# A change to a kernel

A Trainium2 kernel in Tile. Each change is traced through the code before it is run; then its result is given, and at the end why.

## The inputs

From the reference program:

~~~python
D_MODEL = 2048
BATCH = 1
SEQ = 1024
DEPTH = 1
CTX_LEN = 256
GRID_W = 64
N_DIR = 2
D_MIX = D_MODEL
SSD_WIDTH = D_MIX // 2
GDN_WIDTH = D_MIX - SSD_WIDTH
SSD_HEAD_DIM = 64
SSD_HEADS = SSD_WIDTH // SSD_HEAD_DIM
SSD_GROUPS = 2
SSD_HEADS_PER_GROUP = SSD_HEADS // SSD_GROUPS
SSD_STATE = 128
SSD_CONV_DIM = SSD_WIDTH + 2 * SSD_GROUPS * SSD_STATE
GDN_HEAD_DIM = 128
GDN_HEADS = GDN_WIDTH // GDN_HEAD_DIM
GDN_CONV_DIM = 3 * GDN_WIDTH
CONV_K = 5
CHUNK = 128
EPS = 1e-6
OFF_XBC = D_MIX
OFF_DT = OFF_XBC + SSD_CONV_DIM
OFF_QKV = OFF_DT + N_DIR * SSD_HEADS
OFF_BETA = OFF_QKV + GDN_CONV_DIM
OFF_ALPHA = OFF_BETA + N_DIR * GDN_HEADS
IN_DIM = OFF_ALPHA + N_DIR * GDN_HEADS
kernel_name = 'hybrid_ssd_gdn_prefix_dit'
_drawn_inputs = setup_inputs
def setup_inputs(seed: int = 0) -> dict:
    key = jax.random.key(seed)
    ks = jax.random.split(key, 20)
    f32 = jnp.float32
    def nrm(k, shape, s):
        return jax.random.normal(k, shape, f32) * s
    return {
        'x': nrm(ks[0], (BATCH, SEQ, D_MODEL), 1.0),
        'c': nrm(ks[1], (BATCH, D_MODEL), 1.0),
        'ctx': nrm(ks[2], (BATCH, CTX_LEN, D_MODEL), 1.0),
        'c_ctx': nrm(ks[3], (D_MODEL,), 1.0),
        'w_ada': nrm(ks[4], (DEPTH, D_MODEL, 3 * D_MODEL), 0.5 * D_MODEL ** -0.5),
        'b_ada': nrm(ks[5], (DEPTH, 3 * D_MODEL), 0.01),
        'pre_norm_w': 1.0 + nrm(ks[6], (DEPTH, D_MODEL), 0.05),
        'post_norm_w': 1.0 + nrm(ks[7], (DEPTH, D_MODEL), 0.05),
        'w_in': nrm(ks[8], (DEPTH, D_MODEL, IN_DIM), D_MODEL ** -0.5),
        'conv_ssd_w': nrm(ks[9], (DEPTH, CONV_K, SSD_CONV_DIM), CONV_K ** -0.5),
        'conv_ssd_b': nrm(ks[10], (DEPTH, SSD_CONV_DIM), 0.02),
        'conv_gdn_w': nrm(ks[11], (DEPTH, CONV_K, GDN_CONV_DIM), CONV_K ** -0.5),
        'ssd_a_log': jnp.log(jax.random.uniform(ks[12], (DEPTH, N_DIR, SSD_HEADS), f32, 1.0, 16.0)),
        'ssd_dt_bias': _dt_bias_init(ks[13], (DEPTH, N_DIR, SSD_HEADS)),
        'ssd_d': 1.0 + nrm(ks[14], (DEPTH, SSD_HEADS), 0.1),
        'ssd_norm_w': 1.0 + nrm(ks[15], (DEPTH, SSD_WIDTH), 0.05),
        'gdn_a_log': jnp.log(jax.random.uniform(ks[16], (DEPTH, N_DIR, GDN_HEADS), f32, 1.0, 16.0)),
        'gdn_dt_bias': _dt_bias_init(ks[17], (DEPTH, N_DIR, GDN_HEADS)),
        'gdn_norm_w': 1.0 + nrm(ks[18], (DEPTH, GDN_HEAD_DIM), 0.05),
        'w_out': nrm(ks[19], (DEPTH, D_MIX, D_MODEL), D_MIX ** -0.5),
    }
def setup_inputs(seed=0):
    import zlib
    import numpy as np
    out = dict(_drawn_inputs(seed))
    spreads = {}
    factors = {'ctx': 5.364,
     'c_ctx': 7.95,
     'b_ada': 4.902,
     'post_norm_w': 3.73,
     'conv_ssd_b': 7.994,
     'ssd_d': 4.766,
     'ssd_norm_w': 4.248,
     'gdn_norm_w': 7.333}
    for name, (base, spread) in spreads.items():
        noise = np.random.default_rng([zlib.crc32(name.encode()), seed]).standard_normal(out[name].shape)
        drawn = base * np.exp(spread * noise) if base else spread * noise
        out[name] = jnp.asarray(drawn.astype(out[name].dtype))
    for name, factor in factors.items():
        out[name] = (out[name] * factor).astype(out[name].dtype)
    return out
~~~

## The kernel

This version passes the check below. Parts that the changes do not touch are left out, as marked.

~~~python
from contextlib import ExitStack
import concourse.bass as bass
import concourse.tile as tile
from concourse import mybir
from concourse._compat import with_exitstack
F32 = mybir.dt.float32
F32R = mybir.dt.float32r
F16 = mybir.dt.float16
I32 = mybir.dt.int32
AF = mybir.ActivationFunctionType
ALU = mybir.AluOpType
P = 128
DM = 2048
KB = DM // P
KH = KB // 2
NL = 1024
NC = 256
T = NL + NC
NCH = T // P
NLC = NL // P
# ... lines 21 to 26 stand in the diff
EXP_BITS = 0x7F800000
OFF_XBC = 2048
OFF_DT = 3584
OFF_QKV = 3616
OFF_BETA = 6688
class Layer:
    def __init__(self, ctx, tc, a, out):
        self.ctx, self.tc, self.nc, self.a, self.out = ctx, tc, tc.nc, a, out
        self.pool = lambda name, bufs=1, **kw: ctx.enter_context(tc.tile_pool(name=name, bufs=bufs, **kw))
        self.const = self.pool("const")
        self.phase_pool = None
        self.psum = self.pool("psum", bufs=1, space=bass.MemoryType.PSUM)
        self.dram = self.pool("dram", space=bass.MemoryType.DRAM)
        self.ncopy = 0
    def phase(self, **tags):
        if self.phase_pool is not None:
            self.phase_pool.close()
        self.phase_pool = ExitStack()
        self.phase_tags = tags
        self.psm = self.phase_pool.enter_context(self.tc.tile_pool(name="psm", bufs=1, space=bass.MemoryType.PSUM,
                                                                   reuse_waits="tile"))
    def ps(self, tag="m"):
        return self.psm.tile([P, 512], F32, tag=tag, name="ps_" + tag, bufs=self.phase_tags[tag])
    def psd(self):
        return self.psum.tile([P, 512], F32, tag="d", name="ps_d", bufs=2)
    def pss(self):
        return self.psum.tile([P, 512], F32, tag="s", name="ps_s", bufs=1)
    def c(self, shape, name):
        return self.const.tile(shape, F32, tag=name, name=name)
    def m(self, shape, name):
        return self.mix.tile(shape, F32, tag=name, name=name)
    def transpose(self, out, in_):
        n = in_.shape[0]
        self.nc.tensor.transpose(out=out, in_=in_, identity=self.ident[:n, :n])
# ... lines 61 to 65 left out
        self.mneg = self.m([P, 2, P], "mneg")
# ... lines 67 to 78 left out
        self.ysq = self.c([P, 9], "ysq")
# ... lines 80 to 98 left out
    def inverse_of(self, pool, a, b):
        t = pool.tile([P, 1], F32, tag="inv", name="inv", bufs=6)
# ... lines 101 to 103 left out
    def params(self):
        nc, a = self.nc, self.a
        ld = self.ctx_start.enter_context(self.tc.tile_pool(name="ld", bufs=1, side="right"))
        r1 = ld.tile([112, P], F32, tag="r1", name="r1")
        r2 = ld.tile([81, P], F32, tag="r2", name="r2")
        r3 = ld.tile([120, P], F32, tag="r3", name="r3")
        rd = ld.tile([8, 2], F32, tag="rd", name="rd")
        rd2 = ld.tile([8, 2, 64], F32, tag="rd2", name="rd2")
# ... lines 112 to 119 left out
        q(out=r2[72:80], in_=a["ssd_norm_w"].rearrange("o (k p) -> (o k) p", p=P))
        q(out=r2[80:81], in_=a["gdn_norm_w"])
        q(out=r3, in_=a["conv_gdn_w"].rearrange("o t (k p) -> (o t k) p", p=P))
        q(out=rd, in_=a["ssd_d"].rearrange("o (b h) -> (o b) h", h=2))
        tn = ld.tile([32, P], F32, tag="tn", name="tn")
        nc.scalar.activation(out=tn, in_=r1[0:32], func=AF.Tanh, scale=0.5)
        nc.vector.scalar_tensor_tensor(out=tn, in0=tn, scalar=1.0, in1=r1[0:32], op0=ALU.add, op1=ALU.mult)
        nc.vector.tensor_scalar(out=r1[0:32], in0=tn, scalar1=0.5, scalar2=None, op0=ALU.mult)
        nc.vector.tensor_copy(out=rd2, in_=rd.unsqueeze(2).to_broadcast([8, 2, 64]))
        pt = self.ps()
        self.transpose(pt[:, 0:112], r1)
# ... lines 131 to 140 stand in the diff
        nc.gpsimd.memset(self.cw.bitcast(F32), 0.0)
        nc.vector.tensor_copy(out=self.cw[:, :, 0:4], in_=c4.bitcast(F32))
# ... lines 143 to 151 stand in the diff
        nc.vector.tensor_scalar(out=self.cw_ssd, in0=cols[:, 112:172], scalar1=0.5, scalar2=None, op0=ALU.mult)
        nc.vector.tensor_scalar(out=self.cb_ssd, in0=cols[:, 172:184], scalar1=0.5, scalar2=None, op0=ALU.mult)
        nc.vector.tensor_scalar(out=self.cw_gdn, in0=cols[:, 193:313], scalar1=0.5, scalar2=None, op0=ALU.mult)
    def ada_pool(self, st):
        return st.enter_context(self.tc.tile_pool(name="ada", bufs=2, side="right", reuse_waits="tile"))
    def start(self):
        nc, a = self.nc, self.a
        self.params()
        xs = ExitStack()
        ld = self.ada_pool(xs)
        xp = xs.enter_context(self.tc.tile_pool(name="xp", bufs=2, side="right"))
        U = self.U = self.utp.tile([P, KB, T], F32, tag="u", name="u")
        U16 = U.bitcast(F16)
        self.u16 = [[U16[:, k, i * T:(i + 1) * T] for k in range(KB)] for i in range(2)]
        self.x_tiles(xp)
        self.sh = self.st.tile([P, KB, 2], F32, tag="sh", name="sh", bufs=1)
        self.sc = self.st.tile([P, KB, 2], F32, tag="sc", name="sc", bufs=1)
# ... lines 169 to 171 left out
        for j2 in range(KB // 2):
            self.ada_block(ld, j2)
            for j in (2 * j2, 2 * j2 + 1):
                for m in zb:
                    for h in range(2):
                        nc.tensor.matmul(out=pz[m, h], lhsT=wt[m][j // KH][:, j % KH], rhs=U[:, j, h * 512:h * 512 + 512],
                                         start=(j == 0), stop=(j == KB - 1))
# ... lines 179 to 183 left out
    def u_split(self, ld):
        nc = self.nc
        ssq = ld.tile([P, 2], F32, tag="ssq", name="ssq", bufs=1)
        jk = ld.tile([P, KB * 2], F32, tag="jk", name="jk")
        for i, (src, f) in enumerate(((self.sc, (2.0 * DM) ** 0.5), (self.sh, 2.0 ** 0.5))):
            nc.scalar.activation(out=jk, in_=src.rearrange("p k s -> p (k s)"), func=AF.Square, scale=f * 1.01,
                                 accum_out=ssq[:, i:i + 1])
# ... lines 191 to 197 left out
    def x_tiles(self, ld):
        nc, a = self.nc, self.a
        for t in range(NCH):
# ... lines 201 to 203 left out
            ss = ld.tile([P, 4], F32, tag="ss", name="ss")
            r = ld.tile([P, 1], F32, tag="rx", name="rx")
            for g in range(4):
                jk = ld.tile([P, 512], F32, tag="jx", name="jx", bufs=1)
# ... lines 208 to 212 left out
            for g in range(4):
                pt = self.ps()
# ... lines 215 to 236 left out
    def gate_rows(self):
        st = ExitStack()
        ld = self.ada_pool(st)
# ... lines 240 to 248 left out
    def ada_block(self, ld, j2):
        nc = self.nc
        pt = self.pss()
        for i in range(2):
# ... lines 253 to 256 left out
            for q in range(2):
                self.transpose(pt[:, (2 * q + i) * 4:(2 * q + i) * 4 + 4], row[:, q * P:(q + 1) * P])
        pc = ld.tile([P, 4, 4], F32, tag="pc", name="pc")
        nc.vector.tensor_copy(out=pc.rearrange("p a b -> p (a b)"), in_=pt[:, 0:16])
        for q in range(2):
            j = 2 * j2 + q
            sh, sc = self.sh[:, j], self.sc[:, j]
            nc.vector.scalar_tensor_tensor(out=sh, in0=pc[:, 2 * q, 0:2], scalar=self.b_ada[:, j:j + 1],
                                           in1=pc[:, 2 * q, 2:4], op0=ALU.add, op1=ALU.add)
            nc.vector.scalar_tensor_tensor(out=sc, in0=pc[:, 2 * q + 1, 0:2], scalar=self.b_ada[:, KB + j:KB + j + 1],
                                           in1=pc[:, 2 * q + 1, 2:4], op0=ALU.add, op1=ALU.add)
            nc.vector.tensor_scalar(out=sc, in0=sc, scalar1=1.0, scalar2=self.pre_w[:, j:j + 1],
                                    op0=ALU.add, op1=ALU.mult)
            for s, lo, n in ((0, 0, NL), (1, NL, NC)):
                u = self.U[:, j, lo:lo + n]
                nc.vector.tensor_scalar(out=u, in0=u, scalar1=sc[:, s:s + 1], scalar2=sh[:, s:s + 1],
                                        op0=ALU.mult, op1=ALU.add)
    def w_raw(self, col, n=P, spare=False):
        out = []
        for h in range(2):
            if spare:
                w = self.w16_tile().bitcast(F32).rearrange("p a k n -> p (a k n)").rearrange("p (k n) -> p k n", n=P)
            else:
                w = self.w_tile()
            w = w[:, :, 0:n]
            self.w_load(w, h, col, 0, n)
            out.append(w)
        return out
    def w_load(self, w, h, col, o, n):
        src = self.a["w_in"][0, h * KH * P:(h + 1) * KH * P, col:col + n]
        self.nc.sync.dma_start(out=w[:, :, o:o + n], in_=src.rearrange("(k p) n -> p k n", p=P))
# ... lines 288 to 294 stand in the diff
        ssq = self.wp.tile([P, 2], F32, tag="wsq", name="wsq", bufs=4)
        for h in range(2):
            nc.scalar.activation(out=w16[h][:, 0], in_=w[h], func=AF.Square, accum_out=ssq[:, h:h + 1])
        t = self.scale_of(self.wp, ssq, 2)
        for h in range(2):
            nc.scalar.activation(out=w16[h][:, 0], in_=w[h], func=AF.Copy, scale=t)
            nc.vector.scalar_tensor_tensor(out=w16[h][:, 1], in0=w[h], scalar=t, in1=w16[h][:, 0],
                                           op0=ALU.mult, op1=ALU.subtract)
        return w16, self.inverse_of(self.wp, t, self.us)
    def w_pair(self, col):
        if self.ahead is None:
            self.ahead = (col, self.split(self.w_raw(col)))
        assert self.ahead[0] == col
        w = self.ahead[1]
        self.ahead = None
        i = self.plan.index(col)
        if i + 1 < len(self.plan):
            n = self.plan[i + 1]
            self.ahead = (n, self.split(self.w_raw(n)))
        return w
    def products(self, ps, w16, k, lo, n):
        for i, (a, b) in enumerate(((0, 0), (0, 1), (1, 0))):
            self.nc.tensor.matmul(out=ps, lhsT=w16[k // KH][:, a, k % KH], rhs=self.u16[b][k][:, lo:lo + n],
                                  start=(k == 0 and i == 0), stop=(k == KB - 1 and i == 2))
    def group(self, w16, lo, n):
        ps = self.psd()[:, 0:n]
        for k in range(KB):
            self.products(ps, w16, k, lo, n)
        return ps
    def z_evac(self, m, h, ps, inv):
        nc = self.nc
        t = self.tmp.tile([P, 512], F32, tag="t", name="t")
        f = 0.5
        if inv is not None:
            f = self.wp.tile([P, 1], F32, tag="hinv", name="hinv", bufs=4)
            nc.vector.tensor_scalar(out=f, in0=inv, scalar1=0.5, scalar2=None, op0=ALU.mult)
        nc.scalar.activation(out=t, in_=ps, func=AF.Tanh, scale=f)
        nc.vector.scalar_tensor_tensor(out=t, in0=t, scalar=1.0, in1=ps, op0=ALU.add, op1=ALU.mult)
        nc.scalar.activation(out=t, in_=t, func=AF.Copy, scale=f)
        nc.sync.dma_start(out=self.zd[m][:, h * 512:h * 512 + 512], in_=t)
    def z_blocks(self, ms):
        wt = {m: self.split(self.w_raw(m * P)) for m in ms}
        pz = {(m, h): self.psd() if i == 0 else self.ps() for i, m in enumerate(ms) for h in range(2)}
        for k in range(KB):
# ... lines 339 to 341 left out
        for m in ms:
            for h in range(2):
                self.z_evac(m, h, pz[m, h], wt[m][1])
    def z_block(self, m):
        w, inv = self.w_pair(m * P)
        for h in range(2):
            self.z_evac(m, h, self.group(w, h * 512, 512), inv)
    def conv_block(self, col, taps, bias, ctx_too, pool=None):
        nc = self.nc
        w, inv = self.w_pair(col)
# ... lines 352 to 358 stand in the diff
            if bias is None:
                nc.scalar.activation(out=o, in_=ps, func=AF.Copy, scale=taps[2])
            else:
                nc.scalar.activation(out=o, in_=ps, func=AF.Identity, scale=taps[2], bias=bias)
            o3 = o.rearrange("p (r c) -> p r c", c=rl)
            p3 = ps.rearrange("p (r c) -> p r c", c=rl)
            for tap in (0, 1, 3, 4):
                s = tap - 2
                lo_o, hi_o = max(0, -s), rl - max(0, s)
                nc.vector.scalar_tensor_tensor(out=o3[:, :, lo_o:hi_o], in0=p3[:, :, lo_o + s:hi_o + s],
                                               scalar=taps[tap], in1=o3[:, :, lo_o:hi_o],
                                               op0=ALU.mult, op1=ALU.add)
            t = self.tmp.tile([P, 512], F32, tag="t", name="t")
            nc.scalar.activation(out=t[:, 0:n], in_=o, func=AF.Tanh)
            nc.vector.scalar_tensor_tensor(out=o, in0=t[:, 0:n], scalar=1.0, in1=o, op0=ALU.add, op1=ALU.mult)
        return d
    def ssd_block(self, b, ctx_too=True, pool=None):
        taps = self.cw_ssd[:, b::12]
        return self.conv_block(OFF_XBC + b * P, taps, self.cb_ssd[:, b:b + 1], ctx_too, pool)
    def gdn_block(self, b, ctx_too=True):
        taps = self.cw_gdn[:, b::24]
        return self.conv_block(OFF_QKV + b * P, taps, None, ctx_too)
    def gates(self):
        nc, a = self.nc, self.a
        st = ExitStack()
        ld = st.enter_context(self.tc.tile_pool(name="gt", bufs=1, side="right", reuse_waits="tile"))
        t_ = lambda shape, name: ld.tile(shape, F32, tag=name, name=name)
# ... lines 386 to 389 left out
        w16, inv = self.split(w, 64)
# ... lines 391 to 397 left out
        for g, n in ((0, 8), (8, 2)):
            pt = self.ps()
# ... lines 400 to 408 left out
        be = t_([P, NCH, 16], "be")
# ... lines 410 to 412 left out
        N = NCH * 48
# ... lines 414 to 430 left out
        nc.vector.scalar_tensor_tensor(out=x, in0=x, scalar=0.0, in1=p, op0=ALU.max, op1=ALU.add)
        la = t_([P, NCH, 48], "la")
        nc.vector.tensor_tensor(out=la, in0=x, in1=neg.unsqueeze(1).to_broadcast([P, NCH, 48]), op=ALU.mult)
        self.gr = self.dram.tile([48, T], F32, tag="gr", name="gr")
        for d in range(2):
            rows = t_([48, T], f"rows{d}")
            for g, n in ((0, 4), (4, 4), (8, 2)):
                pt = self.ps()
                for i in range(n):
                    nc.tensor.matmul(out=pt[0:48, i * P:(i + 1) * P], lhsT=la[:, g + i], rhs=self.mask[:, d],
                                     start=True, stop=True)
                nc.scalar.copy(out=rows[:, g * P:(g + n) * P], in_=pt[0:48, 0:n * P])
            for lo in (16 * d, 32 + 8 * d):
                n = 16 if lo < 32 else 8
                nc.sync.dma_start(out=self.gr[lo:lo + n], in_=rows[lo:lo + n])
        pf, pb, pt = self.ps(), self.ps(), self.ps()
        for c in range(NCH):
            o = slice(c * 48, (c + 1) * 48)
            nc.tensor.matmul(out=pf[:, o], lhsT=self.mask[:, 0], rhs=la[:, c], start=True, stop=True)
            nc.tensor.matmul(out=pb[:, o], lhsT=self.mask[:, 1], rhs=la[:, c], start=True, stop=True)
            nc.tensor.matmul(out=pt[:, o], lhsT=self.ones, rhs=la[:, c], start=True, stop=True)
        G = self.G = self.m([P, 48, NCH], "G")
        for d, src in ((0, pf), (1, pb)):
            for lo, n in ((16 * d, 16), (32 + 8 * d, 8)):
                nc.vector.tensor_copy(out=G[:, lo:lo + n, :],
                                      in_=src[:, 0:480].rearrange("p (c j) -> p j c", j=48)[:, lo:lo + n, :])
        tot = pt[:, 0:480].rearrange("p (c j) -> p j c", j=48)
        self.eG = self.m([P, 48, NCH], "eG")
        wE = t_([P, 48, NCH], "wEt")
        self.wE = self.m([P, 16, NCH], "wE")
# ... lines 461 to 467 stand in the diff
        nc.vector.tensor_copy(out=self.wE, in_=wE[:, 32:48])
# ... lines 469 to 483 stand in the diff
            nc.scalar.activation(out=sq[:, 0:n * P], in_=src[:, g * P:(g + n) * P], func=AF.Square)
            for c in range(n):
                nc.tensor.matmul(out=pn[:, o + g + c:o + g + c + 1], lhsT=sq[:, c * P:(c + 1) * P],
                                 rhs=self.ones[:, 0:1], start=True, stop=True)
        nc.vector.tensor_scalar(out=nrm[:, 0:18], in0=pn[:, 0:18], scalar1=EPS, scalar2=None, op0=ALU.add)
        self.pow_(inv[:, 0:18], nrm[:, 0:18], self.mhalf)
        kn = t_([P, NCH], "kn")
        self.pow_(kn, nrm[:, 0:NCH], self.phalf)
# ... lines 492 to 535 stand in the diff
        Q = 2 * NCH
        ft = t_([P, NCH, 32], "ft")
        d1 = self.dram.tile([Q, 4, 32, 32], F32, tag="d1", name="d1", bufs=2)
        d2 = self.dram.tile([Q, 4, 32, 32], F32, tag="d2", name="d2", bufs=2)
        for b in range(4):
            s = slice(32 * b, 32 * b + 32)
# ... lines 542 to 557 stand in the diff
        nc.sync.dma_start(out=xc, in_=d2.rearrange("q b j i -> (b j) q i"))
        xt = t_([P, Q, 32], "xt")
        nc.vector.transpose(out=xt, in_=xc)
        f, g = slice(0, NCH), slice(NCH, Q)
        et = t_([P, NCH, 64], "et")
        for b in range(4):
            s = slice(32 * b, 32 * b + 32)
# ... lines 565 to 576 stand in the diff
        D = (xt[:, f], xc[:, g])
        DT = (xc[:, f], xt[:, g])
        for c in range(NCH):
            for d, r, s in pairs:
# ... lines 581 to 586 stand in the diff
            for d, r, s in (pairs[0], pairs[3]):
                nc.tensor.matmul(out=v3(p3)[B(s), c], lhsT=D[d][B(s), c], rhs=vt[B(s), c], start=True, stop=True)
        for d, r, s in pairs:
            nc.vector.tensor_copy(out=A[B(r), d, :, B(s)], in_=v3(pm)[B(r)])
        for d, r, s in (pairs[0], pairs[3]):
            o = 0 if d == 0 else 32
            nc.vector.tensor_copy(out=et[B(s), :, o:o + 32], in_=v3(p3)[B(s)])
        H = lambda b: slice(64 * b, 64 * b + 64)
        vt2 = t_([P, NCH, 64], "xc")
        for g0 in range(0, NCH, 5):
            pv = self.ps()
            p4 = pv[:, 0:320].rearrange("p (c i) -> p c i", i=64)
            for i in range(5):
                c = g0 + i
                for d, r, s in ((0, 0, 1), (1, 1, 0)):
                    nc.tensor.matmul(out=p4[H(s), i], lhsT=A[H(r), d, c, H(s)], rhs=et[H(r), c], start=True, stop=True)
            nc.scalar.copy(out=vt2[:, g0:g0 + 5], in_=p4)
            pm = self.ps()
            p5 = pm[:, 0:320].rearrange("p (c i) -> p c i", i=64)
            for i in range(5):
                c = g0 + i
                for d, r, s in ((0, 0, 1), (1, 1, 0)):
                    nc.tensor.matmul(out=p5[H(r), i], lhsT=vt2[H(s), c], rhs=A[H(s), d, c, H(s)], start=True, stop=True)
            for d, r, s in ((0, 0, 1), (1, 1, 0)):
                nc.vector.tensor_copy(out=A[H(r), d, g0:g0 + 5, H(s)], in_=p5[H(r)])
# ... lines 612 to 638 stand in the diff
                                                           in1=o[:, c], op0=ALU.mult, op1=ALU.add)
                        else:
                            nc.scalar.activation(out=o[:, c], in_=ps[:, P:2 * P], func=AF.Copy,
# ... lines 642 to 673 stand in the diff
        nc.vector.tensor_tensor(out=ss, in0=ss, in1=s2, op=ALU.mult)
        nc.vector.tensor_scalar(out=ss, in0=ss, scalar1=1.0 / (P * P), scalar2=EPS, op0=ALU.mult, op1=ALU.add)
# ... lines 676 to 694 stand in the diff
        R, PD = 4, 64
        hs = [slice(d * 16 + Q * R, d * 16 + Q * R + R) for d in range(2)]
        bc = lambda ap, n: ap.unsqueeze(2).to_broadcast([P, R, n])
        btok = t_([P, NCH, P], "btok")
        for g, n in ((0, 4), (4, 4), (8, 2)):
            pt = self.ps("y")
            for i in range(n):
                self.transpose(pt[:, i * P:(i + 1) * P], BT[:, (g + i) * P:(g + i + 1) * P])
            nc.scalar.copy(out=btok[:, g:g + n].rearrange("p c k -> p (c k)"), in_=pt[:, 0:n * P])
        h4 = lambda ap: ap.rearrange("p (r q) -> p r q", q=PD)
        yb = t_([P, NLC, R * PD], "yb")
        def xtok(c):
            px = self.ps("x")
            for b in range(2):
                self.transpose(px[:, b * P:(b + 1) * P], xT[b][:, c * P:(c + 1) * P])
            return h4(px[:, 0:2 * P])
        def state(d, c, px, H, first, ps):
            xd = t_([P, R, PD], f"xd{d}", bufs=2)
            nc.vector.tensor_tensor(out=xd, in0=px, in1=bc(self.dtw[:, hs[d], c], PD), op=ALU.mult)
# ... lines 714 to 719 left out
            else:
                nc.vector.tensor_tensor(out=Hn, in0=H, in1=bc(self.cd[:, hs[d], c], PD), op=ALU.mult)
                nc.vector.tensor_tensor(out=Hn, in0=h4(pst), in1=Hn, op=ALU.add)
            return Hn
        def off(d, c, H, po):
# ... lines 725 to 727 left out
        H = None
        for i, c in enumerate([9, 8, 7, 6, 5, 4, 3, 2, 1, 0]):
            ps = self.ps("z")
            if c < NLC:
                po = off(1, c, H, ps)
                nc.vector.tensor_tensor(out=h4(yb[:, c]), in0=h4(po), in1=bc(self.eG[:, hs[1], c], PD), op=ALU.mult)
            if i < NCH - 1:
                H = state(1, c, xtok(c), H, i == 0, ps)
        H = None
        for i, c in enumerate([8, 9, 0, 1, 2, 3, 4, 5, 6, 7]):
            px = xtok(c)
            ps = self.ps("z")
            if c < NLC:
# ... lines 741 to 763 left out
                po = off(0, c, H, ps)
# ... lines 765 to 768 left out
            if i < NCH - 1:
                H = state(0, c, px, H, i == 0, ps)
            if c < NLC:
                pt = self.ps("x")
# ... lines 773 to 779 left out
    def ssd_norm(self, g, hf, xT):
        nc, sp = self.nc, self.sp
        t_ = lambda shape, name, **kw: sp.tile(shape, F32, tag=name, name=name, **kw)
# ... lines 783 to 808 left out
        pb = self.ps("y")
# ... lines 810 to 842 left out
    def wo_prep(self, g):
# ... lines 844 to 847 left out
        for i, q in enumerate(qs):
# ... lines 849 to 855 left out
            jk = self.tmp.tile([P, 512], F32, tag="t", name="jkw").bitcast(F16)
            nc.scalar.activation(out=jk.rearrange("p (k n) -> p k n", n=WO), in_=raw[q], func=AF.Square,
                                 accum_out=ssq[:, i:i + 1])
# ... lines 859 to 871 left out
    def finish(self, first):
# ... lines 873 to 875 left out
        t_ = lambda shape, name, **kw: fp.tile(shape, F32, tag=name, name=name, **kw)
        ss = t_([P, NLC, 8], "sso")
        raw = [t_([P, DM], f"raw{t}") for t in range(NLC)]
        gp = t_([P, DM], "gp")
# ... lines 880 to 885 left out
        w16, inv, banks = first
        for g in range(NWO):
            if g + 1 < NWO:
                ahead = self.wo_prep(g + 1)
            for t in range(NLC):
# ... lines 891 to 896 left out
                jk = t_([P, WO], "jko", bufs=2)
                nc.scalar.activation(out=jk, in_=o, func=AF.Square, accum_out=ss[:, t, g:g + 1])
                if g == NWO - 1:
                    r = t_([P, 1], "ro", bufs=2)
                    nc.vector.tensor_reduce(out=r, in_=ss[:, t], axis=mybir.AxisListType.X, op=ALU.add)
                    nc.vector.tensor_scalar(out=r, in0=r, scalar1=1.0 / DM, scalar2=EPS, op0=ALU.mult, op1=ALU.add)
                    self.pow_(r, r, self.mhalf)
                    for s in (slice(0, NL), slice(NL, DM)):
                        x = t_([P, NL], "xo", bufs=2)
                        nc.sync.dma_start(out=x, in_=a["x"][0, t * P:(t + 1) * P, s])
                        o = raw[t][:, s]
                        nc.vector.scalar_tensor_tensor(out=o, in0=o, scalar=r, in1=gp[:, s], op0=ALU.mult, op1=ALU.mult)
                        nc.vector.tensor_tensor(out=x, in0=o, in1=x, op=ALU.add)
                        nc.sync.dma_start(out=self.out[0, t * P:(t + 1) * P, s], in_=x)
            if g + 1 < NWO:
                w16, inv = ahead
        st.close()
    def y_scale(self):
# ... lines 915 to 917 left out
        nc.scalar.activation(out=jk8, in_=self.ssd_nw, func=AF.Square, scale=(512.0 ** 0.5) * 1.01, accum_out=sq[:, 0:1])
        nc.vector.tensor_reduce(out=sq[:, 1:2], in_=self.ysq[:, 0:8], axis=mybir.AxisListType.X, op=ALU.add)
        self.ys = self.c([P, 1], "ys")
        self.nc.vector.tensor_copy(out=self.ys, in_=self.scale_of(self.wp, sq, 2))
    def build(self):
        tc = self.tc
        self.zd = [self.dram.tile([P, NL], F32, tag=f"zd{m}", name=f"zd{m}") for m in range(16)]
        self.yd = [self.dram.tile([P, NL], F32, tag=f"yd{m}", name=f"yd{m}") for m in range(16)]
        self.y2 = [self.dram.tile([P, 2, NL], F16, tag=f"y2{m}", name=f"y2{m}") for m in range(4)]
        self.yr = [self.dram.tile([P, NL], F32, tag=f"yr{m}", name=f"yr{m}") for m in range(8)]
        main = ExitStack()
        pool = lambda name, bufs: main.enter_context(tc.tile_pool(name=name, bufs=bufs))
        self.utp = self.pool("ut", 1)
# ... lines 931 to 944 stand in the diff
        self.ahead = None
        self.ctx_start = ExitStack()
        self.st = self.ctx_start.enter_context(tc.tile_pool(name="st", bufs=2, side="right"))
        self.phase(m=5)
        self.constants()
        self.start()
# ... lines 951 to 973 stand in the diff
            elif k == "Q":
                self.ssd_quarter(m, [blocks["s", 2 * m + b] for b in range(2)], blocks["s", 8 + m // 2], blocks["s", 10 + m // 2])
            elif k == "N":
                self.y_scale()
                for hf in range(2):
                    self.ssd_norm(0, hf, None)
            elif k == "Z":
                self.z_blocks([7])
            elif k == "F":
                self.y_load()
                w16, inv = self.wo_prep(0)
                for hf in range(2):
                    self.ssd_norm(1, hf, [blocks["s", 4 + b] for b in range(4)])
                banks = {}
                self.phase(m=5)
# ... lines 989 to 991 left out
        sp.close()
        main.close()
        self.finish((w16, inv, banks))
# ... lines 995 to 998 left out
_INS = ['x', 'c', 'ctx', 'c_ctx', 'w_ada', 'b_ada', 'pre_norm_w', 'post_norm_w', 'w_in', 'conv_ssd_w', 'conv_ssd_b',
        'conv_gdn_w', 'ssd_a_log', 'ssd_dt_bias', 'ssd_d', 'ssd_norm_w', 'gdn_a_log', 'gdn_dt_bias', 'gdn_norm_w',
# ... lines 1001 to 1017 left out
~~~

## The check

Each version is built for the chip and then run in the instruction-level simulator with its race detector on. The run must end, and the outputs must be finite and agree with the reference within bounds. A version can fail by a data race, a semaphore race, a deadlock, NaN or inf, wrong values, a read of memory that it has not written, or a refusal by the build. The simulator fills memory that was never written with NaN and refuses most reads of bytes that still belong to an earlier tile. Tile gives a tile its slot at its first write; tiles of one tag take their slots in the order in which the code first writes them, while other ready work may be reordered; a deadlock over slots is found when the kernel is built.

## Change 1, to the kernel above

~~~diff
--- before.py
+++ after.py
@@ -21,6 +21,8 @@
 ROW = 64
 EPS = 1e-6
 NWO = 8
+WB = 6
+CB = 5
 WO = DM // NWO
 NEG = -1.0e30
 TOP = 2.0 ** 14
@@ -131,10 +133,10 @@
         self.transpose(pt[:, 112:193], r2)
         self.transpose(pt[:, 193:313], r3)
         self.transpose(pt[:, 313:321], rd2.rearrange("p a b -> p (a b)"))
-        cols = self.c([P, 321], "cols")
+        cols = ld.tile([P, 321], F32, tag="cols", name="cols")
         nc.vector.tensor_copy(out=cols, in_=pt[:, 0:321])
         cc = cols[:, 0:32].rearrange("p (j k) -> p k j", j=2)
-        self.c4 = c4 = self.const.tile([P, KB, 4], F32R, tag="c4", name="c4")
+        self.c4 = c4 = ld.tile([P, KB, 4], F32R, tag="c4", name="c4")
         nc.vector.tensor_copy(out=c4[:, :, 0:2], in_=cc)
         nc.vector.tensor_tensor(out=c4[:, :, 2:4], in0=cc, in1=c4[:, :, 0:2].bitcast(F32), op=ALU.subtract)
         self.cw = ld.tile([P, KB, P], F32R, tag="cw", name="cw")
@@ -143,9 +145,12 @@
         self.b_ada = cols[:, 32:80]
         self.pre_w = cols[:, 80:96]
         self.post_w = cols[:, 96:112]
-        self.ssd_nw = cols[:, 184:192]
-        self.gdn_nw = cols[:, 192:193]
-        self.ssd_d = cols[:, 313:321]
+        kept = self.c([P, 17], "kept")
+        nc.vector.tensor_copy(out=kept[:, 0:9], in_=cols[:, 184:193])
+        nc.vector.tensor_copy(out=kept[:, 9:17], in_=cols[:, 313:321])
+        self.ssd_nw = kept[:, 0:8]
+        self.gdn_nw = kept[:, 8:9]
+        self.ssd_d = kept[:, 9:17]
         self.cw_ssd = self.c([P, 60], "cw_ssd")
         self.cb_ssd = self.c([P, 12], "cb_ssd")
         self.cw_gdn = self.c([P, 120], "cw_gdn")
@@ -288,7 +293,7 @@
     def w16_tile(self):
         return self.w_tile().rearrange("p k n -> p (k n)").bitcast(F16).rearrange("p (i k n) -> p i k n", i=2, n=P)
     def w_tile(self):
-        return self.wp.tile([P, KH, P], F32, tag="w", name="w", bufs=7)
+        return self.wp.tile([P, KH, P], F32, tag="w", name="w", bufs=WB)
     def split(self, w, n=P):
         nc = self.nc
         w16 = [self.w16_tile()[:, :, :, 0:n] for _ in range(2)]
@@ -352,7 +357,7 @@
         tp = self.wp.tile([P, 5], F32, tag="taps", name="taps", bufs=4)
         nc.vector.tensor_scalar(out=tp, in0=taps, scalar1=inv, scalar2=None, op0=ALU.mult)
         taps = [tp[:, t:t + 1] for t in range(5)]
-        d = (pool or self.cv).tile([P, T], F32, tag="cv", name="cv", bufs=6)
+        d = (pool or self.cv).tile([P, T], F32, tag="cv", name="cv", bufs=2 if pool else CB)
         for lo, n, rl in ((0, 512, ROW), (512, 512, ROW)) + (((NL, NC, NC),) if ctx_too else ()):
             ps = self.group(w, lo, n)
             o = d[:, lo:lo + n]
@@ -461,7 +466,6 @@
         self.cd = self.m([P, 48, NCH], "cd")
         self.dt = self.m([P, 32, NCH], "dt")
         self.dtw = self.m([P, 32, NCH], "dtw")
-        self.neG = self.m([P, 16, NCH], "neG")
         nc.scalar.activation(out=self.eG, in_=G, func=AF.Exp)
         nc.vector.tensor_tensor(out=wE, in0=tot, in1=G, op=ALU.subtract)
         nc.scalar.activation(out=wE, in_=wE, func=AF.Exp)
@@ -469,15 +473,13 @@
         nc.scalar.activation(out=self.cd, in_=tot, func=AF.Exp)
         nc.vector.tensor_copy(out=self.dt, in_=x[:, :, 0:32].rearrange("p c j -> p j c"))
         nc.vector.tensor_tensor(out=self.dtw, in0=self.dt, in1=wE[:, 0:32], op=ALU.mult)
-        nc.vector.tensor_scalar(out=self.neG, in0=self.eG[:, 32:48], scalar1=-1.0, scalar2=None, op0=ALU.mult)
         st.close()
-    def gdn_prep(self, h, qT, kT, vT):
+    def gdn_post(self, h, qT, kT, vT):
         nc, sp = self.nc, self.gp
         t_ = lambda shape, name, **kw: sp.tile(shape, F32, tag=name, name=name, **kw)
-        ktok = t_([P, NCH, P], "ktok")
         vr = vT.rearrange("p (c k) -> p c k", k=P)
         nrm = t_([P, 20], "nrm")
-        inv = t_([P, 20], "inv")
+        inv = t_([P, 20], "inv", bufs=3)
         pn = self.ps()
         for src, o, g, n in ((kT, 0, 0, 4), (kT, 0, 4, 4), (kT, 0, 8, 2), (qT, NCH, 0, 4), (qT, NCH, 4, 4)):
             sq = self.tmp.tile([P, 512], F32, tag="t", name="sq")
@@ -492,44 +494,53 @@
         ik2 = t_([P, NCH], "ik2")
         nc.vector.tensor_tensor(out=ik2, in0=inv[:, 0:NCH], in1=inv[:, 0:NCH], op=ALU.mult)
         pb = t_([P, 2, NCH], "pb")
-        pw = t_([P, 2, NCH], "pw")
+        pw = t_([P, 2, NCH], "pw", bufs=3)
+        nb = t_([P, 2, NCH], "nb", bufs=3)
         for d in range(2):
             nc.vector.tensor_tensor(out=pb[:, d], in0=self.beta[:, d * 8 + h], in1=ik2, op=ALU.mult)
-            nc.vector.tensor_tensor(out=pw[:, d], in0=pb[:, d], in1=self.wE[:, d * 8 + h], op=ALU.mult)
-        nb = t_([P, 2, NCH], "nb")
         nc.vector.tensor_scalar(out=nb, in0=pb, scalar1=-1.0, scalar2=None, op0=ALU.mult)
+        for d in range(2):
+            nc.vector.tensor_tensor(out=pw[:, d], in0=nb[:, d], in1=self.wE[:, d * 8 + h], op=ALU.mult)
+        vq = self.dram.tile([P, NCH, 2, P], F32, tag="vq", name="vq", bufs=3)
+        for g, n in ((0, 4), (4, 4), (8, 2)):
+            pt = self.ps()
+            for i in range(n):
+                self.transpose(pt[:, i * P:(i + 1) * P], vT[:, (g + i) * P:(g + i + 1) * P])
+            nc.vector.tensor_tensor(out=vr[:, g:g + n], in0=pt[:, 0:n * P].rearrange("p (c k) -> p c k", k=P),
+                                    in1=kn[:, g:g + n].unsqueeze(2).to_broadcast([P, n, P]), op=ALU.mult)
+        nc.sync.dma_start(out=vq[:, :, 0], in_=vr)
+        nc.sync.dma_start(out=vq[:, 0:NLC, 1], in_=qT[:, 0:NL].rearrange("p (c k) -> p c k", k=P))
+        return dict(kT=kT, vq=vq, inv=inv, pw=pw, nb=nb)
+    def decay(self, e, d, h, c):
+        nc = self.nc
+        nc.vector.scalar_tensor_tensor(out=e, in0=e, scalar=self.G[:, 32 + d * 8 + h, c:c + 1],
+                                       in1=self.mneg[:, d], op0=ALU.subtract, op1=ALU.min)
+    def gdn_prep(self, h, D):
+        nc, sp = self.nc, self.gp
+        t_ = lambda shape, name, **kw: sp.tile(shape, F32, tag=name, name=name, **kw)
+        kT = D["kT"]
+        D["ktok"] = ktok = t_([P, NCH, P], "ktok", bufs=2)
         for g, n in ((0, 4), (4, 4), (8, 2)):
             pt = self.ps()
             for i in range(n):
                 self.transpose(pt[:, i * P:(i + 1) * P], kT[:, (g + i) * P:(g + i + 1) * P])
             nc.scalar.copy(out=ktok[:, g:g + n].rearrange("p c k -> p (c k)"), in_=pt[:, 0:n * P])
-            pt = self.ps()
-            for i in range(n):
-                self.transpose(pt[:, i * P:(i + 1) * P], vT[:, (g + i) * P:(g + i + 1) * P])
-            nc.vector.tensor_tensor(out=vr[:, g:g + n], in0=pt[:, 0:n * P].rearrange("p (c k) -> p c k", k=P),
-                                    in1=kn[:, g:g + n].unsqueeze(2).to_broadcast([P, n, P]), op=ALU.mult)
-        at = t_([P, 2, NLC, P], "attn")
-        A = t_([P, 2, NCH, P], "A")
+        A = t_([P, 2, NCH, P], "A", bufs=2)
         for c in range(NCH):
             gb = t_([P, 2, P], "gb", bufs=2)
             nc.sync.dma_start(out=gb, in_=self.gr[32:48, c * P:(c + 1) * P].rearrange("(d h) t -> h d t", d=2)[h]
                               .partition_broadcast(P))
             for d in range(2):
-                nc.vector.scalar_tensor_tensor(out=gb[:, d], in0=gb[:, d], scalar=self.G[:, 32 + d * 8 + h, c:c + 1],
-                                               in1=self.mneg[:, d], op0=ALU.subtract, op1=ALU.min)
+                self.decay(gb[:, d], d, h, c)
             nc.scalar.activation(out=gb, in_=gb, func=AF.Exp)
             pk = self.ps()
             kc = kT[:, c * P:(c + 1) * P]
             nc.tensor.matmul(out=pk[:, 0:P], lhsT=kc, rhs=kc, start=True, stop=True)
-            if c < NLC:
-                nc.tensor.matmul(out=pk[:, P:2 * P], lhsT=kc, rhs=qT[:, c * P:(c + 1) * P], start=True, stop=True)
-                nc.vector.tensor_tensor(out=at[:, :, c], in0=gb,
-                                        in1=pk[:, P:2 * P].unsqueeze(1).to_broadcast([P, 2, P]), op=ALU.mult)
             for d in range(2):
-                nc.vector.scalar_tensor_tensor(out=A[:, d, c], in0=gb[:, d], scalar=nb[:, d, c:c + 1],
+                nc.vector.scalar_tensor_tensor(out=A[:, d, c], in0=gb[:, d], scalar=D["nb"][:, d, c:c + 1],
                                                in1=pk[:, 0:P], op0=ALU.mult, op1=ALU.mult)
         self.invert(A)
-        return dict(qT=qT, kT=kT, ktok=ktok, vr=vr, inv=inv, pb=pb, pw=pw, at=at, T=A)
+        D["T"] = A
     def invert(self, A):
         nc, sp = self.nc, self.gp
         t_ = lambda shape, name, **kw: sp.tile(shape, F32, tag=name, name=name, **kw)
@@ -542,16 +553,16 @@
             nc.vector.transpose(out=ft[s], in_=A[s, 0, :, s])
             nc.sync.dma_start(out=d1[NCH:, b].rearrange("q j i -> j q i"), in_=A[s, 1, :, s])
         nc.sync.dma_start(out=d1[0:NCH].rearrange("q b j i -> (b j) q i"), in_=ft)
-        X = t_([4 * Q, 32, 32], "b4", bufs=2)
+        X = t_([4 * Q, 32, 32], "X")
         tp = t_([4 * Q, 256], "tp")
         nc.sync.dma_start(out=X, in_=d1.rearrange("q b j i -> (q b) j i"))
         for k in range(1, 31):
             m = 31 - k
             t = tp[:, 0:m * k].rearrange("p (a b) -> p a b", b=k)
             sh = [4 * Q, m, k]
-            nc.vector.tensor_tensor(out=t, in0=X[:, k + 1:, k:k + 1].to_broadcast(sh),
+            nc.gpsimd.tensor_tensor(out=t, in0=X[:, k + 1:, k:k + 1].to_broadcast(sh),
                                     in1=X[:, k:k + 1, 0:k].to_broadcast(sh), op=ALU.mult)
-            nc.vector.tensor_tensor(out=X[:, k + 1:, 0:k], in0=X[:, k + 1:, 0:k], in1=t, op=ALU.add)
+            nc.gpsimd.tensor_tensor(out=X[:, k + 1:, 0:k], in0=X[:, k + 1:, 0:k], in1=t, op=ALU.add)
         nc.gpsimd.memset(X.rearrange("p a b -> p (a b)")[:, ::33], 1.0)
         nc.sync.dma_start(out=d2.rearrange("q b j i -> (q b) j i"), in_=X)
         xc = t_([P, Q, 32], "xc")
@@ -565,12 +576,12 @@
             nc.scalar.copy(out=A[s, 0, :, s], in_=xt[s, f])
             nc.scalar.copy(out=A[s, 1, :, s], in_=xc[s, g])
         nc.gpsimd.memset(et, 0.0)
-        nc.gpsimd.tensor_copy(out=et[0:32, :, 0:32], in_=xc[0:32, f])
-        nc.gpsimd.tensor_copy(out=et[32:64, :, 32:64], in_=xc[32:64, f])
-        nc.gpsimd.tensor_copy(out=et[64:96, :, 0:32], in_=xt[64:96, g])
-        nc.gpsimd.tensor_copy(out=et[96:128, :, 32:64], in_=xt[96:128, g])
+        nc.vector.tensor_copy(out=et[0:32, :, 0:32], in_=xc[0:32, f])
+        nc.vector.tensor_copy(out=et[32:64, :, 32:64], in_=xc[32:64, f])
+        nc.vector.tensor_copy(out=et[64:96, :, 0:32], in_=xt[64:96, g])
+        nc.vector.tensor_copy(out=et[96:128, :, 32:64], in_=xt[96:128, g])
         vt = t_([P, NCH, 32], "ft")
-        pv, pm, p3 = self.ps(), self.ps(), self.ps()
+        pv = self.ps()
         v3 = lambda ps: ps[:, 0:NCH * 32].rearrange("p (c i) -> p c i", i=32)
         B = lambda b: slice(32 * b, 32 * b + 32)
         pairs = [(0, 0, 1), (0, 2, 3), (1, 1, 0), (1, 3, 2)]
@@ -581,6 +592,7 @@
                 nc.tensor.matmul(out=v3(pv)[B(s), c], lhsT=A[B(r), d, c, B(s)], rhs=DT[d][B(r), c],
                                  start=True, stop=True)
         nc.scalar.copy(out=vt, in_=v3(pv))
+        pm, p3 = self.ps(), self.ps()
         for c in range(NCH):
             for d, r, s in pairs:
                 nc.tensor.matmul(out=v3(pm)[B(r), c], lhsT=vt[B(s), c], rhs=D[d][B(s), c], start=True, stop=True)
@@ -612,27 +624,45 @@
     def gdn_chain(self, h, D):
         nc, sp = self.nc, self.gp
         t_ = lambda shape, name, **kw: sp.tile(shape, F32, tag=name, name=name, **kw)
-        o = t_([P, NLC, P], "b4", bufs=2)
+        o = t_([P, NLC, P], "o")
         S = [None, None]
         order = ([8, 9] + list(range(8)), [9, 8] + list(range(7, -1, -1)))
         seen = set()
+        def ahead(d, c):
+            kc = D["kT"][:, c * P:(c + 1) * P]
+            vq = t_([P, 2, P], f"vq{d}", bufs=2)
+            if c >= NLC:
+                nc.sync.dma_start(out=vq[:, 0], in_=D["vq"][:, c, 0])
+                return kc, vq, None
+            nc.sync.dma_start(out=vq, in_=D["vq"][:, c])
+            at = t_([P, P], f"at{d}", bufs=2)
+            nc.sync.dma_start(out=at, in_=self.gr[32 + d * 8 + h, c * P:(c + 1) * P].partition_broadcast(P))
+            self.decay(at, d, h, c)
+            nc.scalar.activation(out=at, in_=at, func=AF.Exp)
+            pq = self.ps("k")
+            nc.tensor.matmul(out=pq[:, 0:P], lhsT=kc, rhs=vq[:, 1], start=True, stop=True)
+            nc.vector.tensor_tensor(out=at, in0=at, in1=pq[:, 0:P], op=ALU.mult)
+            return kc, vq, at
+        nxt = [ahead(d, order[d][0]) for d in range(2)]
         for step in range(NCH):
             for d in range(2):
                 c = order[d][step]
                 col = 32 + d * 8 + h
                 lat = c < NLC
-                kc = D["kT"][:, c * P:(c + 1) * P]
+                kc, vq, at = nxt[d]
+                if step + 1 < NCH:
+                    nxt[d] = ahead(d, order[d][step + 1])
                 ps = self.ps(f"c{d}")
                 if step == 0:
-                    r = D["vr"][:, c]
+                    r = vq[:, 0]
                 else:
                     nc.tensor.matmul(out=ps[:, 0:P], lhsT=kc, rhs=S[d], start=True, stop=True)
                     if lat:
-                        nc.tensor.matmul(out=ps[:, P:2 * P], lhsT=D["qT"][:, c * P:(c + 1) * P], rhs=S[d],
+                        nc.tensor.matmul(out=ps[:, P:2 * P], lhsT=vq[:, 1], rhs=S[d],
                                          start=True, stop=True)
                     r = t_([P, P], f"r{d}")
-                    nc.vector.scalar_tensor_tensor(out=r, in0=ps[:, 0:P], scalar=self.neG[:, d * 8 + h, c:c + 1],
-                                                   in1=D["vr"][:, c], op0=ALU.mult, op1=ALU.add)
+                    nc.vector.scalar_tensor_tensor(out=r, in0=ps[:, 0:P], scalar=self.eG[:, col, c:c + 1],
+                                                   in1=vq[:, 0], op0=ALU.mult, op1=ALU.subtract)
                     if lat:
                         if c in seen:
                             nc.vector.scalar_tensor_tensor(out=o[:, c], in0=ps[:, P:2 * P], scalar=self.eG[:, col, c:c + 1],
@@ -642,32 +672,33 @@
                                                  scale=self.eG[:, col, c:c + 1])
                 px = ps[:, 2 * P:3 * P]
                 nc.tensor.matmul(out=px, lhsT=D["T"][:, d, c], rhs=r, start=True, stop=True)
-                x = t_([P, P], f"x{d}", bufs=2)
+                x = t_([P, P], f"r{d}")
                 xw = t_([P, P], f"xw{d}", bufs=1)
                 last = step == NCH - 1
                 if not last:
                     nc.vector.tensor_scalar(out=xw, in0=px, scalar1=D["pw"][:, d, c:c + 1], scalar2=None, op0=ALU.mult)
                 if lat:
-                    nc.scalar.activation(out=x, in_=px, func=AF.Copy, scale=D["pb"][:, d, c:c + 1])
+                    nc.scalar.activation(out=x, in_=px, func=AF.Copy, scale=D["nb"][:, d, c:c + 1])
                 if not last:
                     pS = ps[:, 3 * P:4 * P]
                     nc.tensor.matmul(out=pS, lhsT=D["ktok"][:, c], rhs=xw, start=True, stop=True)
                     Sn = t_([P, P], f"S{d}", bufs=2)
                     if step == 0:
-                        nc.vector.tensor_copy(out=Sn, in_=pS)
+                        nc.vector.tensor_scalar(out=Sn, in0=pS, scalar1=-1.0, scalar2=None, op0=ALU.mult)
                     else:
                         nc.vector.scalar_tensor_tensor(out=Sn, in0=S[d], scalar=self.cd[:, col, c:c + 1],
                                                        in1=pS, op0=ALU.mult, op1=ALU.add)
                     S[d] = Sn
                 if lat:
                     po = ps[:, 2 * P:3 * P]
-                    nc.tensor.matmul(out=po, lhsT=D["at"][:, d, c], rhs=x, start=True, stop=True)
+                    nc.tensor.matmul(out=po, lhsT=at, rhs=x, start=True, stop=True)
                     nc.vector.tensor_tensor(out=o[:, c], in0=po, in1=o[:, c], op=ALU.add)
                     seen.add(c)
         ss = t_([P, NLC], "ss")
-        jk = t_([P, P], "tp")
         for c in range(NLC):
-            nc.scalar.activation(out=jk, in_=o[:, c], func=AF.Square, accum_out=ss[:, c:c + 1])
+            if c % 4 == 0:
+                jk = self.tmp.tile([P, 512], F32, tag="t", name="jk")
+            nc.scalar.activation(out=jk[:, c % 4 * P:(c % 4 + 1) * P], in_=o[:, c], func=AF.Square, accum_out=ss[:, c:c + 1])
         s2 = t_([P, NLC], "s2")
         iq = D["inv"][:, NCH:NCH + NLC]
         nc.vector.tensor_tensor(out=s2, in0=iq, in1=iq, op=ALU.mult)
@@ -676,19 +707,21 @@
         self.pow_(ss, ss, self.mhalf)
         nc.vector.tensor_tensor(out=ss, in0=ss, in1=iq, op=ALU.mult)
         nc.vector.tensor_scalar(out=ss, in0=ss, scalar1=P ** -0.5, scalar2=None, op0=ALU.mult)
-        z = t_([P, NL], "b4", bufs=2)
-        nc.sync.dma_start(out=z, in_=self.zd[8 + h])
+        y2 = t_([P, 2], "y2")
         for g in range(2):
-            pt = self.ps()
+            s = slice(g * 512, g * 512 + 512)
+            z = self.tmp.tile([P, 512], F32, tag="t", name="z")
+            nc.sync.dma_start(out=z, in_=self.zd[8 + h][:, s])
+            pt = self.ps(f"c{g}")
             for i in range(4):
                 c = 4 * g + i
                 nc.scalar.activation(out=o[:, c], in_=o[:, c], func=AF.Copy, scale=ss[:, c:c + 1])
                 self.transpose(pt[:, i * P:(i + 1) * P], o[:, c])
-            zs = z[:, g * 512:g * 512 + 512]
-            nc.vector.scalar_tensor_tensor(out=zs, in0=pt, scalar=self.gdn_nw, in1=zs, op0=ALU.mult, op1=ALU.mult)
-        jk = t_([P, NL], "b4", bufs=2)
-        nc.scalar.activation(out=jk, in_=z, func=AF.Square, accum_out=self.ysq[:, h:h + 1])
-        nc.sync.dma_start(out=self.yd[8 + h], in_=z)
+            nc.vector.scalar_tensor_tensor(out=z, in0=pt, scalar=self.gdn_nw, in1=z, op0=ALU.mult, op1=ALU.mult)
+            nc.sync.dma_start(out=self.yd[8 + h][:, s], in_=z)
+            nc.scalar.activation(out=o[:, 4 * g:4 * g + 4].rearrange("p c k -> p (c k)"), in_=z, func=AF.Square,
+                                 accum_out=y2[:, g:g + 1])
+        nc.vector.tensor_tensor(out=self.ysq[:, h:h + 1], in0=y2[:, 0:1], in1=y2[:, 1:2], op=ALU.add)
     def ssd_quarter(self, Q, xT, BT, CT):
         nc, sp = self.nc, self.sp
         t_ = lambda shape, name, **kw: sp.tile(shape, F32, tag=name, name=name, **kw)
@@ -931,14 +964,14 @@
         self.wp = self.pool("wp", 2)
         self.tmp = self.pool("tmp", 2)
         self.mix = pool("mix", 1)
-        gdn = lambda h: [("g", 8 + h), ("g", 16 + h), ("g", h)]
+        gdn = lambda h: [("g", 8 + h), ("g", 16 + h), ("g", h), ("V", h)]
         z = lambda *ms: [("z", m) for m in ms]
-        fill = {0: [12, 13], 1: [14, 15], 2: [0, 1], 3: [2, 3], 4: [], 5: [], 6: [], 7: []}
-        steps = gdn(0)
+        fill = {0: [12], 1: [13], 2: [14], 3: [15], 4: [0], 5: [1], 6: [2], 7: [3]}
+        steps = gdn(0) + [("P", 0)] + gdn(1)
         for h in range(8):
-            steps += [("M", h)] + (gdn(h + 1) if h < 7 else []) + z(*fill[h])
+            steps += [("C", h)] + ([("P", h + 1)] if h < 7 else []) + (gdn(h + 2) if h < 6 else []) + z(*fill[h])
         s_ = lambda *bs: [("s", b) for b in bs]
-        steps += s_(8, 10, 0, 1) + [("Q", 0)] + s_(2, 3) + [("Q", 1)] + s_(9, 11, 4, 5) + [("N", 0)] + [("Q", 2)] + s_(6, 7)
+        steps += s_(8, 0, 1, 10) + [("Q", 0)] + s_(2, 3) + [("Q", 1)] + s_(9, 4, 5, 11) + [("N", 0)] + [("Q", 2)] + s_(6, 7)
         steps += [("Q", 3)] + z(4, 5, 6) + [("Z", 0), ("F", 0)]
         off = dict(z=0, s=OFF_XBC, g=OFF_QKV)
         self.plan = [off[k] + m * P for k, m in steps if k in off]
@@ -951,23 +984,27 @@
         self.cv = pool("cv", 5)
         self.z_blocks([10, 11])
         self.gates()
-        blocks = {}
+        blocks, heads = {}, {}
         gp, sp = ExitStack(), ExitStack()
         for k, m in steps:
             if k == "g":
                 blocks[m] = self.gdn_block(m, ctx_too=m >= 8)
             elif k == "z":
                 self.z_block(m)
-            elif k == "M":
+            elif k == "V":
                 if m == 0:
                     self.gate_rows()
                     self.ctx_start.close()
-                    self.phase(m=3, c0=1, c1=1)
+                    self.phase(m=2, c0=1, c1=1, k=1)
                     self.gp = gp.enter_context(tc.tile_pool(name="gp", bufs=1, side="right", reuse_waits="tile"))
-                self.gdn_chain(m, self.gdn_prep(m, blocks[m], blocks[8 + m], blocks[16 + m]))
+                heads[m] = self.gdn_post(m, blocks[m], blocks[8 + m], blocks[16 + m])
+            elif k == "P":
+                self.gdn_prep(m, heads[m])
+            elif k == "C":
+                self.gdn_chain(m, heads[m])
             elif k == "s":
-                blocks["s", m] = self.ssd_block(m, ctx_too=m // 2 != 5)
-                if m == 8:
+                blocks["s", m] = self.ssd_block(m, ctx_too=m // 2 != 5, pool=self.sp if m // 2 == 5 else None)
+                if m == 1:
                     gp.close()
                     self.phase(x=2, y=2, z=1)
                     self.sp = sp.enter_context(tc.tile_pool(name="sp", bufs=1, side="right", reuse_waits="tile"))
~~~

### Trace

1. Hunks in order.
- Constants WB=6, CB=5.
- `cols` and `c4` move from `const` to `ld`.
- `kept` [P,17] copies cols 184:193 and 313:321.
- Tag "w" goes 7→6 buffers; tag "cv" goes 6→5, or 2 in a passed pool.
- `neG` is removed.
- `gdn_prep` splits into `gdn_post` (norms, vq to DRAM) and `gdn_prep` (ktok, A); `inv`, `pw`, `nb` get 3 buffers, `ktok` and `A` 2.
- `invert`: tag "X", recurrence on GpSimd, et copies on VectorE, later pm/p3.
- `gdn_chain`: `ahead`, PSUM tag "k", flipped signs, x on tag r{d}, z in `tmp`, y2.
- Build: steps V/P/C, new fill, CT blocks in `sp`, phase m=2,c0,c1,k.

2. Do any readers of `cols` outlive `ld`? `ld` belongs to `ctx_start`, closed at V0 after `self.gate_rows()`. The readers of b_ada and pre_w are in `ada_block`, inside `start`. `cw_ssd`, `cb_ssd` and `cw_gdn` are copied in `params`. ssd_nw, gdn_nw and ssd_d are read later, through `kept`: 184:192→0:8, 192→8, 313:321→9:17. These match. Any readers of post_w and of c4 beyond start would be in left-out lines; `gate_rows` precedes the close.

3. Tag "w", 6 slots. In `w_pair`, the current w16 holds 2, the next raw 2 and the next w16 2: exactly 6. The following raw is requested only at the next `w_pair`, when the older w16 is released by matmuls already emitted. `z_blocks([10,11])`: after m=10, 2 w16 are live; m=11 adds 2+2=6. For `z_blocks([7])`, `ahead` is None and 4 suffice. How `wo_prep` obtains its raw tiles is left out.

4. Tag "cv", 5 slots, taken from the free pool at first write. k0,v0,q0 use 3. V0 ends with both vq DMAs, freeing v0,q0. k1,v1 take two; q1 takes a freed one (live k0,k1,v1,q1 = 4). C0 frees k0. At gdn(2), k1,k2,v2,q2 are live: 4. The same holds at h=5 with heads 6 and 7. For the ssd part: s8,s0,s1, then s2,s3 with s8: at most 5. Late: s9,s4,s5,s6,s7 is exactly 5, with s10 and s11 in `sp` with 2 buffers. `self.sp` is set when m==1, before s10 is evaluated. No slot waits on a later user.

5. PSUM banks: m2+c0+c1+k = 5, plus d 2 and s 1 = 8. In `invert`, pv is read by `nc.scalar.copy(out=vt, ...)` before pm,p3 start, so two m slots suffice. In `gdn_post`, pn is read into nrm before the first pt. gates needs pf,pb,pt, but runs in phase m=5. The tail uses c0 for g=0 and c1 for g=1 after the last chain tiles. No cycle.

6. vq contents. `vq[:, :, 0]` gets all ten chunks; `vq[:, 0:NLC, 1]` gets eight. `ahead` for c≥8 reads only `[:, c, 0]` and returns at None, so the unwritten plane is never fetched. qT beyond 1024 is unwritten, but neither sq (4+4 chunks) nor the DMA reads it. DRAM dependencies are Tile's, since D["vq"] is a pool tile.

7. Attention. The old gb row was `gr[32:48]` viewed (d h), index h: row 32+d*8+h. The new DMA reads `gr[32 + d*8 + h, ...]`, the same. decay, Exp, then pq = kc.T @ q: same value and orientation as before. [P,P] shapes agree.

8. Signs. Step 0 (c=8 or 9, context): r=+v, px=T v, xw uses pw=nb·wE, negative; `Sn` multiplies pS by -1, giving positive S. Step 1: r=eG·kS−v = −r_old; px negated; times negative pw gives the old xw; S=cd·S+pS is right. Step 2, first latent for d=0: x=nb·px equals the old pb·px. Step 9 skips S only. `eG[:, col]` is the row neG was made from. No latent chunk occurs at step 0, so x never takes step 0's unflipped sign.

9. Slots in the chain. r{d} has one buffer: r is last read by the T matmul; x is written from that result, so the slot is free. x is released by the po matmul, before the next r. vq{d} and at{d} have 2: current plus next; the call for step+2 waits for step's readers, all emitted earlier. k has one bank: pq is read by `tensor_tensor` directly. po reuses px's columns after xw and x read them, a tracked dependency.

10. ktok/A at 2: P(h+1) follows C(h), one live plus one being built. `D["nb"]`, `D["kT"]`, `D["inv"]`, `D["T"]`, `D["ktok"]` and `D["pw"]` each have a writer before the first read.

11. GpSimd recurrence: operands are SBUF fp32 on 80 partitions; per the Trainium skill's GPSIMD reference, each core works on its own 16 partitions, and `tensor_tensor` is a GpSimd instruction. k=1: out columns 0:1, reads column 1 and row 1; k=30: m=1, t 30 elements; k=15: 16·15=240 ≤ 256. Output rows k+1.. do not overlap the column k or row k being read. VectorE et copies keep partitions and wait on the memset by tracking.

12. Tail. jk covers four chunks per tmp tile. z is loaded per half; zd[12..15] come from fills 0..3, before C4..C7. Squares overwrite o[4g:4g+4] only after its transposes. y2 sums to ysq. Fine.

13. z blocks over all steps: 12,13,14,15,0,1,2,3,4,5,6 and 7, with 8 to 11 done earlier: complete. Plan columns stay unique.

14. Space during gp. Growth: ktok 5120, A 10240, attn −8192, b4 −8192, X+o +8192, x −2048, vq 4096, at 2048, small ones about 490: about +11750 B. Savings: w 4096, cv 5120, neG 640, cols 1284, c4 256, less kept 68: 11328 B. Net is about +420 B. Absolute: U 81920, w 24576, cv 25600, tmp 4096, mix about 10600, const with the small tiles of `wp` about 3000, gp about 62200: about 212000 B against about 208 KiB. The hidden small tiles and their padding prevent an exact total; the printed lines show no overflow, but this is the thinnest margin. sp phase: +10240 −11396 +68, smaller than before.

15. Weighing: values, slots, banks and orders close. The riskiest new access is the re-read of v and q through DRAM in `ahead`, closed by `nc.sync.dma_start(out=vq[:, 0:NLC, 1], ...)` and the `c >= NLC` return. The remaining danger is SBUF space, undecidable by a few hundred bytes. A pass is expected.

Verdict before the run: it passes the check (chance of passing: 77 in 100).

### Result

The version passed the check.

## Why change 1 passed

A near version deadlocked:

~~~text
DeadlockException: Deadlock detected!
Tile cv_19822 (needed by I-19872, InstActivation from kernel.py::367) is waiting for a slot of tag 'cv' (without tag= or offset=, a tile's tag is its name) of pool 'cv' (bufs=5); all of that tag's slots are held by cv_18208, cv_18406, cv_18547, cv_18745, cv_19624.
Tile w_20511 (needed by I-20514, InstActivation from kernel.py::302) is waiting for a slot of tag 'w' (without tag= or offset=, a tile's tag is its name) of pool 'wp' (bufs=6); all of that tag's slots are held by w_19602, w_19603, w_19800, w_19801, w_20507, w_20509.
[cut]
~~~

From that version to this one:

~~~diff
--- before.py
+++ after.py
@@ -358,5 +358,5 @@
         nc.vector.tensor_scalar(out=tp, in0=taps, scalar1=inv, scalar2=None, op0=ALU.mult)
         taps = [tp[:, t:t + 1] for t in range(5)]
-        d = (pool or self.cv).tile([P, T], F32, tag="cv", name="cv", bufs=CB)
+        d = (pool or self.cv).tile([P, T], F32, tag="cv", name="cv", bufs=2 if pool else CB)
         for lo, n, rl in ((0, 512, ROW), (512, 512, ROW)) + (((NL, NC, NC),) if ctx_too else ()):
             ps = self.group(w, lo, n)
@@ -972,5 +972,5 @@
             steps += [("C", h)] + ([("P", h + 1)] if h < 7 else []) + (gdn(h + 2) if h < 6 else []) + z(*fill[h])
         s_ = lambda *bs: [("s", b) for b in bs]
-        steps += s_(8, 10, 0, 1) + [("Q", 0)] + s_(2, 3) + [("Q", 1)] + s_(9, 11, 4, 5) + [("N", 0)] + [("Q", 2)] + s_(6, 7)
+        steps += s_(8, 0, 1, 10) + [("Q", 0)] + s_(2, 3) + [("Q", 1)] + s_(9, 4, 5, 11) + [("N", 0)] + [("Q", 2)] + s_(6, 7)
         steps += [("Q", 3)] + z(4, 5, 6) + [("Z", 0), ("F", 0)]
         off = dict(z=0, s=OFF_XBC, g=OFF_QKV)
@@ -1004,6 +1004,6 @@
                 self.gdn_chain(m, heads[m])
             elif k == "s":
-                blocks["s", m] = self.ssd_block(m, ctx_too=m // 2 != 5)
-                if m == 8:
+                blocks["s", m] = self.ssd_block(m, ctx_too=m // 2 != 5, pool=self.sp if m // 2 == 5 else None)
+                if m == 1:
                     gp.close()
                     self.phase(x=2, y=2, z=1)
~~~

The tightest place is tag `"cv"`, cut to 5 slots by `CB = 5`. From the first write of `s7` until `Q 3` has read its blocks, the SSD tail needs `s9`, `s11`, `s4`, `s5`, `s6`, `s7` together. `Q 3` reads 6, 7, 9 and 11, and `ssd_norm(1, ...)` under `"F"` reads 4 to 7. That is six blocks.

The passing version puts `s10` and `s11` elsewhere: `pool=self.sp if m // 2 == 5 else None`, with `bufs=2 if pool else CB`. The pool `cv` then holds exactly five: 9, 4, 5, 6, 7. The reordered `s_(8, 0, 1, 10)` with `if m == 1:` creates `self.sp` before `s10` needs it.

The near version kept all six in `cv`. Its message matches: `cv_18208`, `cv_18406`, `cv_18547`, `cv_18745` and `cv_19624` hold the slots, likely `s9`, `s11`, `s4`, `s5`, `s6`, and `cv_19822`, likely `s7`, waits. The last readers of the five holders come later in the code and need `s7` or follow work that does. The wait on `w_20511` is likely a consequence.

The rule comes from the message: a tile waits while all slots of its tag are held. The build found the cycle, so no program reached a chip.

The trace in hindsight. The forecast was right. Step 4 decided it: "s9,s4,s5,s6,s7 is exactly 5, with s10 and s11 in `sp`", and it also closed the creation of `self.sp` before `s10`.

Step 8, "Step 9 skips S only", is false: `if not last:` also skips `xw`, harmlessly, since only the S matmul reads `xw`.

Step 14's net growth recounts to about +424 B before padding, and its total to about 211992 B against about 208 KiB. It rested on estimated small tiles. The pass settles that space doubt, and step 3's open one about how `wo_prep` obtains its raw tiles. Step 13's claim for z blocks 8 and 9 rested on left-out lines.

To carry over. When a change lowers a tag's buffer count, list, at each new tile's first write, that tile and every earlier tile of that tag still to be read or written. If some are moved to another pool, check that the pool is opened before their first allocation.
